# A change to a kernel

A Trainium2 kernel in raw Bass. Each change is traced through the code before it is run; then its result is given, and at the end why.

## The inputs

From the reference program:

~~~python
D_MODEL = 1024
BATCH = 1
SEQ = 512
DEPTH = 1
D_MIX = D_MODEL
HGRN_HEADS = 4
HGRN_HEAD_DIM = 128
D_HGRN = HGRN_HEADS * HGRN_HEAD_DIM
HGRN_CHUNK = 64
TMLP_GROUPS = 4
TMLP_GROUP_DIM = 128
D_TMLP = TMLP_GROUPS * TMLP_GROUP_DIM
TMLP_CHUNK = 128
D_IN = 4 * D_HGRN + 2 * D_TMLP
N_EXPERT_GROUPS = 4
EXPERTS_PER_GROUP = 8
N_EXPERTS = N_EXPERT_GROUPS * EXPERTS_PER_GROUP
TOP_K_IN_GROUP = 2
D_EXPERT = 256
RMS_EPS = 1e-6
LN_EPS = 1e-5
F_FLOOR = 1e-30
kernel_name = "hybrid_hgrn2_tokenmlp_hmoe"
_drawn_inputs = setup_inputs
def setup_inputs(seed: int = 0) -> dict:
    key = jax.random.key(seed)
    ks = jax.random.split(key, 20)
    f32 = jnp.float32
    nrm = lambda k, shape, scale: jax.random.normal(k, shape, f32) * scale
    gain = lambda k, shape: 1.0 + 0.05 * jax.random.normal(k, shape, f32)
    P = TMLP_CHUNK
    return {
        "x": jax.random.normal(ks[0], (BATCH, SEQ, D_MODEL), f32),
        "lb_logits": nrm(ks[1], (DEPTH, D_HGRN), 0.5),
        "norm_mix": gain(ks[2], (DEPTH, D_MODEL)),
        "w_in": nrm(ks[3], (DEPTH, D_MODEL, D_IN), D_MODEL ** -0.5),
        "hgrn_norm": gain(ks[4], (DEPTH, HGRN_HEAD_DIM)),
        "tmlp_ln_g": gain(ks[5], (DEPTH, D_TMLP)),
        "tmlp_ln_b": nrm(ks[6], (DEPTH, D_TMLP), 0.02),
        "w_spatial": nrm(ks[7], (DEPTH, TMLP_GROUPS, P, P), 0.5 * P ** -0.5),
        "b_spatial": 1.0 + nrm(ks[8], (DEPTH, TMLP_GROUPS, P), 0.05),
        "w_out": nrm(ks[9], (DEPTH, D_MIX, D_MODEL), D_MIX ** -0.5),
        "norm_ffn": gain(ks[10], (DEPTH, D_MODEL)),
        "w_router_group": nrm(ks[11], (DEPTH, D_MODEL, N_EXPERT_GROUPS), D_MODEL ** -0.5),
        "w_router_expert": nrm(ks[12], (DEPTH, D_MODEL, N_EXPERTS), D_MODEL ** -0.5),
        "w_gate": nrm(ks[13], (DEPTH, N_EXPERTS, D_MODEL, D_EXPERT), D_MODEL ** -0.5),
        "w_up": nrm(ks[14], (DEPTH, N_EXPERTS, D_MODEL, D_EXPERT), D_MODEL ** -0.5),
        "w_down": nrm(ks[15], (DEPTH, N_EXPERTS, D_EXPERT, D_MODEL), D_EXPERT ** -0.5),
        "norm_final": gain(ks[16], (D_MODEL,)),
    }
def setup_inputs(seed=0):
    import zlib
    import numpy as np
    out = dict(_drawn_inputs(seed))
    spreads = {}
    factors = {'tmlp_ln_g': 2.734, 'tmlp_ln_b': 5.56}
    for name, (base, spread) in spreads.items():
        noise = np.random.default_rng([zlib.crc32(name.encode()), seed]).standard_normal(out[name].shape)
        drawn = base * np.exp(spread * noise) if base else spread * noise
        out[name] = __import__('jax').numpy.asarray(drawn.astype(out[name].dtype))
    for name, factor in factors.items():
        out[name] = (out[name] * factor).astype(out[name].dtype)
    return out
~~~

## The kernel

This version passes the check below. Parts that the changes do not touch are left out, as marked.

~~~python
from contextlib import ExitStack
import concourse.bass as bass
from concourse import mybir
ALU = mybir.AluOpType
ACT = mybir.ActivationFunctionType
AX = mybir.AxisListType.X
F32 = mybir.dt.float32
F32R = mybir.dt.float32r
BF16 = mybir.dt.bfloat16
I32 = mybir.dt.int32
U32 = mybir.dt.uint32
P = 128
RMS_EPS = 1e-6
LN_EPS = 1e-5
F_FLOOR = 1e-30
SLOTS = 64
EMPTY = 4096
LOWEST = -3.0e38
def hybrid_trunk(nc, x, norm_mix, w_in, hgrn_norm, ln_g, ln_b, w_spatial, b_spatial, w_out,
                 norm_ffn, w_rg, w_re, w_gate, w_up, w_down, norm_final, out):
    T, D = x.shape
    NT, KD = T // P, D // P
    G = w_spatial.shape[0]
    C = w_spatial.shape[1]
    NG = w_rg.shape[1]
    NE = w_re.shape[1]
    EPG = NE // NG
    F = w_gate.shape[2]
    KF = F // P
    NL = NG + NE
    HALF = D // 2
    UNIT = 2 * P
    PAIRS = NE // 2
    ROUNDS = T // SLOTS
    LEVELS = C.bit_length() - 1
    assert G * C == HALF and C == P and F == 2 * P and NT == 4 and SLOTS * 2 == P
    assert w_in.shape[1] == 6 * HALF and PAIRS % 2 == 0
    expert_rows = nc.dram_tensor("expert_rows", (2 * T, D), F32, kind="Internal").ap()
    w_in_v = w_in.rearrange("(p k) e -> p k e", k=KD)
    w_out_v = w_out.rearrange("(p k) e -> p k e", k=KD)
    with ExitStack() as ctx:
        def sb(name, shape, dt=F32):
            return ctx.enter_context(nc.sbuf_tensor(name, shape, dt))
        def sem(name):
            return ctx.enter_context(nc.semaphore(name))
# ... lines 46 to 48 left out
        def at(name, first, shape, dt=F32):
            return nc.alloc_sbuf_tensor_at(name, shape, dt, offset=arena_at + 4 * first)
# ... lines 51 to 88 left out
        SPARE = 2
# ... lines 90 to 95 left out
        er = [er_sb[:, t] for t in range(NT)]
        ident = sb("ident", [P, P])
        ones_b = sb("ones_b", [P, P], BF16)
        before_b = sb("before_b", [P, P], BF16)
        level_mask = sb("level_mask", [P, LEVELS, C])
        gain_mix = sb("gain_mix", [P, KD])
        gnorm = sb("gnorm", [P, C])
        ws_raw = sb("ws_raw", [P, G, C])
        wsT = sb("wsT", [P, G, C])
        bs_raw = sb("bs_raw", [G, C])
        bsT = sb("bsT", [P, G])
        gain_ffn = sb("gain_ffn", [P, D])
        wr_g = sb("wr_g", [P, KD, NG])
# ... lines 109 to 123 left out
        def rt(half, *shape):
            n = 1
            for d in shape:
                n *= d
            v = rt_flat[:, rt_used[half]:rt_used[half] + n]
            rt_used[half] += n
            assert rt_used[half] <= (half + 1) * G * T
            if len(shape) == 2:
                return v.rearrange("p (a b) -> p a b", a=shape[0])
            if len(shape) == 3:
                return v.rearrange("p (a b c) -> p a b c", a=shape[0], b=shape[1])
            return v
# ... lines 136 to 168 left out
        bank = ctx.enter_context(nc.psum_tensor("bank", [P, 8, HALF], F32))
# ... lines 170 to 173 left out
        w_hi_ready = sem("w_hi_ready")
        w_lo_ready = sem("w_lo_ready")
        s_const = sem("const_made")
        s_cstep = sem("const_step")
        warm = sem("warm_value")
# ... lines 179 to 185 left out
        hT_hi = sem("hT_hi")
        hT_lo = sem("hT_lo")
        wsT_done = sem("wsT_done")
        wsT_ready = sem("wsT_ready")
        z_done = sem("z_done")
        z_out = sem("z_out")
# ... lines 192 to 270 left out
        SMALL = 8
        COL = [1, 0, 5, 2, 3, 4]
        UNITS_IN, UNITS = 12, 16
        NZ = 2 * NT + 8 * NT
        K_AT, UPDATE_AT, HEADS_AT = 33, 35, 37
        LOGIT_BANK = [4, 6, 5, 4]
        O_BANK, MIX_BANK = [7, 3, 4, 5], [6, 0, 1, 2]
        LEVEL_AT = [2 * NT + 1 + 3 * n for n in range(LEVELS + 1)]
        Z_BANKS = 3
        def more_steps(eng):
            return eng.value_load(steps[0:1, 0:1], min_val=0, max_val=(ROUNDS - 1) * PAIRS // 2)
        def double_steps(eng):
            return more_steps(eng) + PAIRS // 2
        def z_count(blk, t):
            return blk * NT + t + 1 if blk < 2 else 2 * NT + (blk - 2) * 2 * NT + NT + t + 1
        def unit_done(u):
            return 2 * (u + 1) if u < 4 else 2 * NT + (u - 3) * NT
        def pair_w(w, q):
            return w[q * 2:q * 2 + 2] if isinstance(q, int) else w[bass.ds(q * 2, 2)]
        def load_gate_up(sp, b, q):
            for g, w in enumerate((w_gate, w_up)):
                sp.dma_start(wgu[b][:, :, g, :],
                             pair_w(w, q).rearrange("e (p k) f -> p e (k f)", k=KD)).then_inc(wgu_loaded[b], 16)
        def load_down(sp, b, q):
            sp.dma_start(wd[b], pair_w(w_down, q).rearrange("e (p k) d -> p e (k d)", k=KF))\
              .then_inc(wd_loaded[b], 16)
        @block.sync
        def _(sp):
            for t in range(NT):
                sp.dma_start(x_sb[:, t, :], x[t * P:(t + 1) * P, :]).then_inc(s_x[t], 16)
            loads = [(ws_raw[:, :, :], w_spatial.rearrange("g t s -> t g s")),
                     (bs_raw[:, :], b_spatial),
                     (gnorm[:, :], hgrn_norm.unsqueeze(0).to_broadcast([P, C])),
                     (lng[:, :], ln_g.unsqueeze(0).to_broadcast([P, HALF])),
# ... lines 305 to 309 left out
            for u in range(UNITS):
# ... lines 311 to 315 left out
                if u >= 2:
                    sp.wait_ge(w_lo_ready, u - 1)
                sp.dma_start(w_raw[:, u % 2], src).then_inc(raw_loaded[u % 2], 16)
                if u == 1:
# ... lines 320 to 332 left out
            def next_gate_up(b, n, pair):
                sp.wait_ge(gu_done, n)
                load_gate_up(sp, b, pair)
            def next_down(b, n, pair):
                sp.wait_ge(down_done, n)
                load_down(sp, b, pair)
# ... lines 339 to 365 left out
        def _(pool):
            made = [0]
            def step(ins):
                made[0] += 1
                ins.then_inc(s_cstep, 1)
                pool.wait_ge(s_cstep, made[0])
            step(pool.memset(ident[:, :], 0.0))
            pool.affine_select(out=ident[:, :], in_=ident[:, :], compare_op=ALU.not_equal, fill=1.0, base=0,
                               pattern=[[-1, P]], channel_multiplier=1).then_inc(s_const, 1)
            pool.wait_ge(w_hi_ready, 1)
            pool.tensor_tensor(w_lo[:, 0], w_raw[:, 0], w_hi[:, 0].bitcast(F32), ALU.subtract).then_inc(w_lo_ready, 1)
            pool.wait_ge(s_small, 16 * SMALL)
            pool.affine_select(out=ws_raw[:, :, :], in_=ws_raw[:, :, :], compare_op=ALU.is_ge, fill=0.0, base=0,
                               pattern=[[0, G], [-1, C]], channel_multiplier=1).then_inc(s_const, 1)
            step(pool.memset(level_mask[:, :, :], 0.0))
            for n in range(LEVELS):
# ... lines 382 to 387 left out
                last = pool.affine_select(out=right, in_=right, compare_op=ALU.is_ge, fill=0.0, base=h - 1,
                                          pattern=[[2 * h, nb], [0, h]], channel_multiplier=-1)
            last.then_inc(s_const, 1)
            step(pool.memset(ones_b[:, :], 1.0))
            pool.affine_select(out=before_b[:, :], in_=ones_b[:, :], compare_op=ALU.is_gt, fill=0.0, base=0,
                               pattern=[[1, P]], channel_multiplier=-1).then_inc(s_const, 1)
            step(pool.iota(iota_i[:, :], pattern=[[1, P]], base=0, channel_multiplier=0))
            pool.tensor_copy(iota_e[:, :], iota_i[:, 0:NE])
            pool.tensor_copy(iota_s[:, :], iota_i[:, :])
            step(pool.iota(row_i[:, :, :], pattern=[[2 * P, NT], [1, 2]], base=-EMPTY, channel_multiplier=2))
            pool.tensor_copy(row_f[:, :, :], row_i[:, :, :])
            pool.tensor_scalar(first_w[:, :], iota_i[:, 0:NG], -1.0, float(NG), ALU.mult, ALU.add)
            pool.tensor_scalar(limits[:, :], iota_i[:, 0:ROUNDS], float(SLOTS), 0.0, ALU.mult, ALU.add)
            pool.tensor_copy(wr[:, :, 0:NG], wr_g[:, :, :])
            pool.tensor_copy(wr[:, :, NG:NL], wr_e[:, :, :]).then_inc(s_const, 1)
            pool.wait_ge(ln_norm, NT)
            for t in range(NT):
                step(pool.tensor_tensor(v_tok[:, t, :], v_tok[:, t, :], lng[:, :], ALU.mult))
                pool.tensor_tensor(v_tok[:, t, :], v_tok[:, t, :], lnb[:, :], ALU.add).then_inc(vn_ready, 1)
            for t in range(NT):
                pool.wait_ge(z_out, z_count(4, t))
                gt = y_sb[:, t, 0:HALF].rearrange("p (h v) -> p h v", h=G)
                pool.tensor_tensor(gt, gt, gnorm[:, :].unsqueeze(1).to_broadcast([P, G, C]), ALU.mult)\
                    .then_inc(gg_ready, 1)
            for t in range(NT):
                pool.wait_ge(part_ready[0], t + 1)
                pool.wait_ge(h2T_done, t + 1)
                pool.tensor_tensor(h2[:, t, :], h2[:, t, :], h2_part[0][:, t, :], ALU.subtract)\
                    .then_inc(rest_ready, 1)
            for t in range(NT):
                pool.wait_ge(part_ready[1], t + 1)
                pool.wait_ge(rest_ready, t + 1)
                pool.tensor_tensor(h2_part[2][:, t, :], h2[:, t, :], h2_part[1][:, t, :], ALU.subtract)\
                    .then_inc(part_ready[2], 1)
            pool.wait_ge(steps_ready, 1)
            extra = more_steps(pool)
            n_double = extra + PAIRS // 2
            def scatter(b, step_n, limit):
                pool.wait_ge(yo_a, step_n + 1)
                pool.wait_ge(yo_d, step_n + 1)
                src = tab[:, step_n:step_n + 1] if isinstance(step_n, int) else tab[:, bass.ds(step_n, 1)]
                pool.tensor_copy(cur[:, b:b + 1], src).then_inc(cur_ready, 1)
                pool.wait_ge(cur_ready, step_n + 1)
                pool.indirect_dma_start(
                    expert_rows, bass.IndirectOffsetOnAxis(ap=cur[:, b:b + 1], axis=0), yo[b], None,
                    bounds_check=limit(), oob_is_err=False).then_inc(scattered[b], 16)
            pool.wait_ge(tab_ready, 1)
            scatter(0, 0, lambda: 2 * T - 1)
            with pool.If(extra > 0):
                pool.wait_ge(tab_ready, ROUNDS)
            with pool.Fori(1, n_double) as m:
                scatter(1, m * 2 - 1, lambda: pool.snap(m + (2 * T - 1)))
                scatter(0, m * 2, lambda: pool.snap(m + 2 * T))
            scatter(1, n_double * 2 - 1, lambda: pool.snap(n_double + (2 * T - 1)))
            pool.wait_ge(fin_loaded, 16)
            for t in range(2):
                pool.wait_ge(f_scaled, t + 1)
                pool.tensor_tensor(out_sb[:, t, :], out_sb[:, t, :], gain_fin, ALU.mult).then_inc(f_out, 1)
        @block.scalar
        def _(act):
            act.dma_start(gain_mix[:, :], norm_mix.rearrange("(p k) -> p k", k=KD)).then_inc(s_gain, 16)
            act.wait_ge(warm, 1)
            act.activation(stat_f[:, :, 0], stat_f[:, :, 1], ACT.Sqrt)
            for t in range(NT):
                act.wait_ge(s_x[t], 16)
                act.activation(junk[:, t, :], x_sb[:, t, :], ACT.Square, accum_out=stat_x[:, t, 0:1]).then_inc(x_ss, 1)
            act.wait_ge(x_ms, 1)
            act.activation(stat_x[:, :, 2], stat_x[:, :, 1], ACT.Sqrt).then_inc(x_sd, 1)
            def split_high(u):
                act.wait_ge(raw_loaded[u % 2], 16 * (u // 2 + 1))
                if u >= UNITS_IN + 2:
                    act.wait_ge(wo_done, NT * (u - UNITS_IN - 1))
                elif u >= 2:
                    act.wait_ge(z_done, unit_done(u - 2))
                act.activation(w_hi[:, u % 2], w_raw[:, u % 2], ACT.Copy).then_inc(w_hi_ready, 1)
            for t in range(2):
                act.wait_ge(x_rs, 1)
                act.activation(y_sb[:, t, :], x_sb[:, t, :], ACT.Copy, scale=stat_x[:, t, 3:4]).then_inc(xn_act, 1)
            act.wait_ge(s_gain, 16)
            for k in range(KD):
                if k == 2:
                    split_high(0)
                act.wait_ge(xT_done, k + 1)
                act.activation(hi_T[:, k, :], bank[:, k, :], ACT.Copy, scale=gain_mix[:, k:k + 1])\
                   .then_inc(hT_hi, 1)
            act.wait_ge(wsT_done, 1)
            act.activation(wsT[:, :, :].rearrange("p g t -> p (g t)"), bank[:, 5, :], ACT.Copy)
            act.activation(bsT[:, :], bank[:, 6, 0:G], ACT.Copy).then_inc(wsT_ready, 1)
            def k_by_token():
                for h in range(G):
                    act.wait_ge(kt_done, h + 1)
                    act.activation(k_tok[:, h].rearrange("p c k -> p (c k)"), bank[:, 5 + h % 2, :], ACT.Copy)\
                       .then_inc(kt_ready, 1)
            def head_norms():
                for h in range(G):
                    act.wait_ge(o_done, h + 1)
                    if h >= 2:
                        act.wait_ge(o_ms, h - 1)
                    act.activation(squares[:, h % 2, :], bank[:, O_BANK[h], :], ACT.Square).then_inc(o_sq, 1)
                act.wait_ge(o_ms, G + 1)
                act.activation(o_r[:, :, :], o_ss[:, :, :], ACT.Sqrt).then_inc(o_sd, 1)
            split_high(1)
            for u in range(UNITS_IN):
                blk = u // 2
                if u >= 1:
                    split_high(u + 1)
                if blk == 4 and u % 2 == 0:
                    act.wait_ge(bn_done, 1)
                    act.activation(ln_r[:, :], bn2[:, :, 1], ACT.Sqrt).then_inc(ln_sd, 1)
                for n in range(2 if blk < 2 else NT):
                    j = unit_done(u - 1) + n
                    act.wait_ge(z_done, j + 1)
                    if blk < 2:
                        act.activation((fT, qT)[blk][:, j % NT, :], bank[:, j % Z_BANKS, :],
                                       (ACT.Sigmoid, ACT.Silu)[blk]).then_inc(z_out, 1)
                    else:
                        c0 = (u % 2) * UNIT
                        dst = [v_tok[:, n, c0:c0 + UNIT], i_tok[:, n, c0:c0 + UNIT], y_sb[:, n, c0:c0 + UNIT],
                               y_sb[:, n, HALF + c0:HALF + c0 + UNIT]][blk - 2]
                        act.activation(dst, bank[:, j % Z_BANKS, 0:UNIT],
                                       (ACT.Gelu, ACT.Copy, ACT.Silu, ACT.Gelu)[blk - 2]).then_inc(z_out, 1)
                    if j == K_AT:
                        k_by_token()
                    if j == HEADS_AT:
                        head_norms()
            split_high(UNITS_IN + 1)
            for t in range(NT):
                act.wait_ge(yT_done, t + 1)
                act.activation(hi_T[:, :, t * P:(t + 1) * P],
                               bank[:, 2 * (t % 2):2 * (t % 2) + 2, :].rearrange("p a (k t) -> p (a k) t", t=P),
                               ACT.Copy).then_inc(yT_hi, 1)
            split_high(UNITS_IN + 2)
            split_high(UNITS_IN + 3)
            def mean_square(t):
                act.wait_ge(x2_ready, 3 * NT + t + 1)
                act.activation(junk[:, t, :], x_sb[:, t, :], ACT.Square, accum_out=stat_2[:, t, 0:1]).then_inc(x2_ss, 1)
                act.wait_ge(x2_ms, t + 1)
                act.activation(stat_2[:, t, 2:3], stat_2[:, t, 1:2], ACT.Sqrt).then_inc(x2_sd, 1)
            def h2T_out(t):
                act.wait_ge(h2T_done, t + 1)
                act.activation(hT[:, 0:4, t * P:(t + 1) * P],
                               bank[:, 2 * (t % 2), :].rearrange("p (k t) -> p k t", k=4), ACT.Copy).then_inc(h2T_a, 1)
            def part(n, t):
                act.wait_ge(rest_ready if n else h2_ready, t + 1)
                act.activation(h2_part[n][:, t, :], h2[:, t, :], ACT.Copy).then_inc(part_ready[n], 1)
            def logits_T_out(t):
                act.wait_ge(logit_done, t + 1)
                act.activation(logits_T[:, t * P:(t + 1) * P], bank[0:NL, LOGIT_BANK[t], 0:P], ACT.Copy)\
                   .then_inc(logits_T_ready, 1)
            act.activation(stat_x[:, :, 2], stat_x[:, :, 1], ACT.Sqrt)
            mean_square(0)
            mean_square(1)
            part(0, 0)
            mean_square(2)
            h2T_out(0)
            mean_square(3)
            h2T_out(1)
            part(0, 1)
            h2T_out(2)
            part(0, 2)
            h2T_out(3)
            part(0, 3)
            logits_T_out(0)
            logits_T_out(1)
            part(1, 0)
            logits_T_out(2)
            logits_T_out(3)
            for t in range(1, NT):
                part(1, t)
            act.wait_ge(h2_ready, NT)
            act.dma_start(gain_fin, norm_final.unsqueeze(0).to_broadcast([P, D])).then_inc(fin_loaded, 16)
            act.wait_ge(r_dve, 1)
            act.activation(g_exp, g_exp, ACT.Exp).then_inc(r_act, 1)
            act.wait_ge(r_dve, 2)
            act.activation(egap, gap, ACT.Exp).then_inc(r_act, 1)
            act.wait_ge(steps_ready, 1)
            n_double = double_steps(act)
            def gathered_T(n):
                act.wait_ge(hgT_done, n)
                act.activation(hgT[:, 0:4, :], bank[:, 3, :].rearrange("p (k s) -> p k s", k=4), ACT.Copy)\
                   .then_inc(hgT_a, 1)
            def silu(n):
                act.wait_ge(gu_done, n)
                act.activation(silu_g, bank[:, 0, 0:F], ACT.Silu).then_inc(silu_done, 1)
            def hidden_T(n):
                act.wait_ge(hidT_done, n)
                act.activation(hidT, bank[:, 5, 0:F].rearrange("p (k s) -> p k s", k=KF), ACT.Copy)\
                   .then_inc(hidT_ready, 1)
            def rows_out(b, n, uses):
                act.wait_ge(down_done, n)
                if uses is not None:
                    act.wait_ge(scattered[b], uses)
                act.activation(yo[b][:, 0:HALF], bank[:, 1, :], ACT.Copy).then_inc(yo_a, 1)
            gathered_T(1)
            silu(1)
            gathered_T(2)
            hidden_T(1)
            silu(2)
            rows_out(0, 1, None)
            gathered_T(3)
            hidden_T(2)
            silu(3)
            rows_out(1, 2, None)
            gathered_T(4)
            hidden_T(3)
            with act.Fori(1, n_double - 1) as i:
                for b in (1, 0):
                    o = 1 if b else 2
                    silu(i * 2 + (o + 1))
                    rows_out(1 - b, i * 2 + o, i * 16)
                    gathered_T(i * 2 + (o + 2))
                    hidden_T(i * 2 + (o + 1))
            silu(n_double * 2)
            rows_out(0, n_double * 2 - 1, n_double * 16 - 16)
            hidden_T(n_double * 2)
            rows_out(1, n_double * 2, n_double * 16 - 16)
            def scale(t):
                act.wait_ge(f_rs, t + 1)
                act.activation(out_sb[:, t, :], x_sb[:, t, :], ACT.Copy, scale=stat_f[:, t, 3:4]).then_inc(f_scaled, 1)
            for t in range(NT):
                act.wait_ge(f_y, t + 1)
                act.activation(junk_last[:, t, :], x_sb[:, t, :], ACT.Square, accum_out=stat_f[:, t, 0:1])\
                   .then_inc(f_ss, 1)
                act.wait_ge(f_ms, t + 1)
                act.activation(stat_f[:, t, 2:3], stat_f[:, t, 1:2], ACT.Sqrt).then_inc(f_sd, 1)
                if t < 2:
                    scale(t)
        @block.vector
        def _(dve):
            n_link = [0]
            def link(ins):
                n_link[0] += 1
                ins.then_inc(s_dve, 1)
                dve.wait_ge(s_dve, n_link[0])
            dve.memset(stat_f[:, :, 1], 1.0).then_inc(warm, 1)
            dve.memset(tab[:, :], EMPTY)
            dve.wait_ge(x_ss, NT)
            dve.tensor_scalar(stat_x[:, :, 1], stat_x[:, :, 0], 1.0 / D, RMS_EPS, ALU.mult, ALU.add).then_inc(x_ms, 1)
            dve.wait_ge(x_sd, 1)
            dve.reciprocal(stat_x[:, :, 3], stat_x[:, :, 2]).then_inc(x_rs, 1)
            dve.wait_ge(x_rs, 1)
            for t in range(2, NT):
                dve.tensor_scalar(y_sb[:, t, :], x_sb[:, t, :], stat_x[:, t, 3:4], None, ALU.mult)\
                   .then_inc(xn_ready, 1)
            def split_low(u):
                dve.wait_ge(w_hi_ready, u + 1)
                dve.tensor_tensor(w_lo[:, u % 2], w_raw[:, u % 2], w_hi[:, u % 2].bitcast(F32), ALU.subtract)\
                   .then_inc(w_lo_ready, 1)
            for k in range(KD):
                dve.wait_ge(hT_hi, k + 1)
                dve.scalar_tensor_tensor(out=lo_T[:, k, :], in0=bank[:, k, :], scalar=gain_mix[:, k:k + 1],
                                         in1=hi_T[:, k, :].bitcast(F32), op0=ALU.mult, op1=ALU.subtract)\
                   .then_inc(hT_lo, 1)
            split_low(1)
            for h in range(G):
                if h >= 2:
                    split_low(h)
                dve.wait_ge(z_out, h + 1)
                dve.tensor_scalar(kT[:, h, :], fT[:, h, :], -1.0, 1.0, ALU.mult, ALU.add)
                dve.tensor_scalar(fT[:, h, :], fT[:, h, :], F_FLOOR, None, ALU.max).then_inc(fk_ready, 1)
            def merge(n, h):
                j = 1 << (n - 1)
                f = fT[:, h, :].rearrange("p (b two j) -> p b two j", two=2, j=j)
                dve.wait_ge(decayed, n * G + h + 1)
                dve.tensor_tensor(f[:, :, 1, j - 1], f[:, :, 1, j - 1], f[:, :, 0, j - 1],
                                  ALU.mult).then_inc(f_merged, 1)
            def level(n):
                for h in range(G):
                    u = n * G + h
                    dve.wait_ge(attn_done, u + 1)
                    src = bank[:, 5 + h % 2, :].rearrange("p (c t) -> p c t", c=NT)
                    if n == 0:
                        dve.wait_ge(s_const, 5)
                        dve.tensor_tensor(attn[:, h], src, ident[:, :].unsqueeze(1).to_broadcast([P, NT, C]),
                                          ALU.mult).then_inc(attn_kept, 1)
                        dve.wait_ge(fk_ready, G)
                        dve.tensor_tensor(qT[:, h, :], qT[:, h, :], fT[:, h, :], ALU.mult).then_inc(decayed, 1)
                        continue
                    dve.wait_ge(attn_kept, u - G + 1)
                    j = 1 << (n - 1)
                    mask = level_mask[:, n - 1, :].rearrange("p (b two j) -> p b two j", two=2, j=j)[:, :, 1, :]
                    dve.copy_predicated(
                        attn[:, h].rearrange("p c (b two j) -> p c b two j", two=2, j=j)[:, :, :, 1, :],
                        mask.unsqueeze(1).to_broadcast([P, NT, C // (2 * j), j]).bitcast(I32),
                        bank[:, 5 + h % 2, 0:T // 2].rearrange("p (c b j) -> p c b j", c=NT, j=j))\
                       .then_inc(attn_kept, 1)
                    q, k, f = (a[:, h, :].rearrange("p (b two j) -> p b two j", two=2, j=j) for a in (qT, kT, fT))
                    nb = T // (2 * j)
                    if n >= 2:
                        dve.wait_ge(f_merged, (n - 2) * G + h + 1)
                    dve.wait_ge(decayed, (n - 1) * G + h + 1)
                    dve.tensor_tensor(q[:, :, 1, :], q[:, :, 1, :],
                                      f[:, :, 0, j - 1:j].to_broadcast([P, nb, j]), ALU.mult)
                    dve.tensor_tensor(k[:, :, 0, :], k[:, :, 0, :],
                                      f[:, :, 1, j - 1:j].to_broadcast([P, nb, j]), ALU.mult).then_inc(decayed, 1)
                    if h >= 1:
                        merge(n, h - 1)
                if n >= 1:
                    merge(n, G - 1)
            split_low(4)
            split_low(5)
            level(0)
            level(1)
            split_low(6)
            for t in range(NT):
                dve.wait_ge(z_out, z_count(2, t))
                for g in range(G):
                    last = dve.bn_stats(bn6[:, t, g, :], v_tok[:, t, g * C:(g + 1) * C])
                link(last)
                for g in range(G):
                    last = dve.bn_aggr(bn2[:, t * G + g, :], bn6[:, t, g, :])
            link(last)
            dve.tensor_scalar(bn2[:, :, 1], bn2[:, :, 1], LN_EPS, None, ALU.add).then_inc(bn_done, 1)
            level(2)
            split_low(7)
            level(3)
            split_low(8)
            level(4)
            level(5)
            split_low(9)
            dve.wait_ge(ln_sd, 1)
            link(dve.reciprocal(ln_r[:, :], ln_r[:, :]))
            for t in range(NT):
                for g in range(G):
                    n = t * G + g
                    last = dve.tensor_scalar(v_tok[:, t, g * C:(g + 1) * C], v_tok[:, t, g * C:(g + 1) * C],
                                             bn2[:, n, 0:1], ln_r[:, n:n + 1], ALU.subtract, ALU.mult)
# ... lines 715 to 747 left out
            dve.wait_ge(z_out, NZ)
            dve.wait_ge(wsT_ready, 1)
            for g in range(G):
                dve.wait_ge(mixed_done, g + 1)
                u = y_sb[:, :, HALF + g * C:HALF + (g + 1) * C]
                dve.scalar_tensor_tensor(out=u, in0=bank[:, MIX_BANK[g], :].rearrange("p (n c) -> p n c", n=NT),
                                         scalar=bsT[:, g:g + 1], in1=u, op0=ALU.add, op1=ALU.mult)\
                   .then_inc(y_ready, 1)
            def residual(u, t):
                v = NT * u + t
                cols = x_sb[:, t, u * UNIT:(u + 1) * UNIT]
                dve.wait_ge(wo_done, v + 1)
                dve.tensor_tensor(cols, cols, bank[:, 5 + v % 3, 0:UNIT], ALU.add).then_inc(x2_ready, 1)
# ... lines 761 to 772 left out
            def norm_sum(t):
                dve.wait_ge(x2_ss, t + 1)
                dve.tensor_scalar(stat_2[:, t, 1:2], stat_2[:, t, 0:1], 1.0 / D, RMS_EPS, ALU.mult, ALU.add)\
                   .then_inc(x2_ms, 1)
            def norm_scale(t):
                dve.wait_ge(x2_sd, t + 1)
                link(dve.reciprocal(stat_2[:, t, 3:4], stat_2[:, t, 2:3]))
                dve.scalar_tensor_tensor(out=h2[:, t, :], in0=x_sb[:, t, :], scalar=stat_2[:, t, 3:4],
                                         in1=gain_ffn[:, :], op0=ALU.mult, op1=ALU.mult).then_inc(h2_ready, 1)
            def h2T_out(t):
                dve.wait_ge(h2T_done, t + 1)
                dve.tensor_copy(hT[:, 4:8, t * P:(t + 1) * P],
                                bank[:, 2 * (t % 2) + 1, :].rearrange("p (k t) -> p k t", k=4)).then_inc(h2T_d, 1)
            LAST = UNITS - UNITS_IN - 1
# ... lines 787 to 844 left out
            def slots_of(c):
                dve.tensor_scalar(round_rank, rank, float(-c * SLOTS), None, ALU.add).then_inc(s_dve, 1)
                n_link[0] += 1
                dve.wait_ge(s_dve, n_link[0])
                dve.tensor_tensor(in_round[:, c % 2, :, :],
                                  iota_s[:, 0:SLOTS].unsqueeze(1).to_broadcast([P, NT * 2, SLOTS]),
                                  round_rank.unsqueeze(2).to_broadcast([P, NT * 2, SLOTS]), ALU.is_equal)\
                   .then_inc(round_ready, 1)
            def later_slots_of(c):
                dve.tensor_scalar(round_rank, rank, float(-c * SLOTS), None, ALU.add).then_inc(later_step, 1)
                dve.wait_ge(later_step, c)
                dve.tensor_tensor(in_round[:, c % 2, :, :],
                                  iota_s[:, 0:SLOTS].unsqueeze(1).to_broadcast([P, NT * 2, SLOTS]),
                                  round_rank.unsqueeze(2).to_broadcast([P, NT * 2, SLOTS]), ALU.is_equal)\
                   .then_inc(round_ready, 1)
            def table_of(c):
                dve.wait_ge(slots_done, c + 1)
                dve.tensor_scalar(tab[:, c * PAIRS:(c + 1) * PAIRS], bank[:, 6 + c % 2, 0:PAIRS],
                                  float(EMPTY), None, ALU.add).then_inc(tab_ready, 1)
            def place_tokens(n):
                dve.tensor_tensor(fills[:, :, :], iota_s[:, :].unsqueeze(1).to_broadcast([P, NT * 2, P]),
                                  slot_no[:, :].unsqueeze(2).to_broadcast([P, NT * 2, P]), ALU.is_equal)\
                   .then_inc(fills_ready, 1)
                dve.wait_ge(fills_ready, n)
            def merge_choices(b, n):
                by_choice = fills[:, :, :].rearrange("p (t j) s -> p t j s", j=2)
                dve.tensor_tensor(slot_of[:, b], by_choice[:, :, 0, :], by_choice[:, :, 1, :], ALU.add)\
                   .then_inc(slot_of_ready, 1)
                dve.tensor_scalar(slot_no[:, :], slot_no[:, :], float(-P), None, ALU.add).then_inc(slot_no_moved, 1)
                dve.wait_ge(slot_of_ready, n)
                dve.wait_ge(slot_no_moved, n)
            def slots_filled(b, n):
                place_tokens(n)
                merge_choices(b, n)
            def gathered_T(n):
                dve.wait_ge(hgT_done, n)
                dve.tensor_copy(hgT[:, 4:8, :], bank[:, 4, :].rearrange("p (k s) -> p k s", k=4)).then_inc(hgT_d, 1)
# ... lines 882 to 903 left out
            table_of(0)
            slots_filled(0, 3)
            dve.wait_ge(steps_ready, 1)
            extra = more_steps(dve)
            with dve.If(extra > 0):
                for c in range(1, ROUNDS):
                    later_slots_of(c)
                    table_of(c)
            n_double = extra + PAIRS // 2
            def hidden(n):
                dve.wait_ge(silu_done, n)
                dve.tensor_tensor(hid, silu_g, bank[:, 0, F:2 * F], ALU.mult).then_inc(hid_ready, 1)
            def rows_out(b, n, uses):
                dve.wait_ge(down_done, n)
                if uses is not None:
                    dve.wait_ge(scattered[b], uses)
                dve.tensor_copy(yo[b][:, HALF:D], bank[:, 2, :]).then_inc(yo_d, 1)
            hidden(1)
            gathered_T(2)
            slots_filled(1, 4)
            hidden(2)
            rows_out(0, 1, None)
            gathered_T(3)
            slots_filled(0, 5)
            hidden(3)
            rows_out(1, 2, None)
            gathered_T(4)
            slots_filled(1, 6)
            with dve.Fori(1, n_double - 1) as i:
                for b in (1, 0):
                    o = 1 if b else 2
                    hidden(i * 2 + (o + 1))
                    rows_out(1 - b, i * 2 + o, i * 16)
                    gathered_T(i * 2 + (o + 2))
                    slots_filled(1 - b, i * 2 + (o + 4))
            hidden(n_double * 2)
            rows_out(0, n_double * 2 - 1, n_double * 16 - 16)
            rows_out(1, n_double * 2, n_double * 16 - 16)
            def combine(t):
                dve.wait_ge(er_loaded[2 * t], 16)
                link(dve.scalar_tensor_tensor(out=x_sb[:, t, :], in0=er[t][:, 0, :], scalar=w_top[:, 0, t:t + 1],
                                              in1=x_sb[:, t, :], op0=ALU.mult, op1=ALU.add))
                dve.wait_ge(er_loaded[2 * t + 1], 16)
                dve.scalar_tensor_tensor(out=x_sb[:, t, :], in0=er[t][:, 1, :], scalar=w_top[:, 1, t:t + 1],
                                         in1=x_sb[:, t, :], op0=ALU.mult, op1=ALU.add).then_inc(f_y, 1)
            def last_norm(t):
                dve.wait_ge(f_ss, t + 1)
                dve.tensor_scalar(stat_f[:, t, 1:2], stat_f[:, t, 0:1], 1.0 / D, RMS_EPS, ALU.mult, ALU.add)\
                   .then_inc(f_ms, 1)
                dve.wait_ge(f_sd, t + 1)
                if t < 2:
                    dve.reciprocal(stat_f[:, t, 3:4], stat_f[:, t, 2:3]).then_inc(f_rs, 1)
                    return
                link(dve.reciprocal(stat_f[:, t, 3:4], stat_f[:, t, 2:3]))
                dve.scalar_tensor_tensor(out=out_sb[:, t, :], in0=x_sb[:, t, :], scalar=stat_f[:, t, 3:4],
                                         in1=gain_fin, op0=ALU.mult, op1=ALU.mult).then_inc(f_last, 1)
            dve.wait_ge(fin_loaded, 16)
            combine(0)
            for t in range(1, NT):
                combine(t)
                last_norm(t - 1)
            last_norm(NT - 1)
        @block.tensor
        def _(pe):
            def transposes(dst, src_of, n, done):
                for a in range(n):
                    last = pe.transpose(dst(a), src_of(a), ident[:, :])
                last.then_inc(done, 1)
            pe.wait_ge(s_const, 1)
            pe.wait_ge(xn_act, 2)
            pe.wait_ge(xn_ready, 2)
            for k in range(KD):
                transposes(lambda t: bank[:, k, t * P:(t + 1) * P], lambda t: y_sb[:, t, k:D:KD], NT, xT_done)
            pe.wait_ge(hT_lo, KD)
            pe.wait_ge(s_const, 2)
            for g in range(G):
                pe.transpose(bank[:, 5, g * C:(g + 1) * C], ws_raw[:, g, :], ident[:, :])
            pe.transpose(bank[:, 6, 0:G], bs_raw[:, :], ident[0:G, 0:G]).then_inc(wsT_done, 1)
            def scores(n):
                for h in range(G):
                    u = n * G + h
                    if u < 2:
                        pe.wait_ge(wsT_ready, 1)
                    else:
                        pe.wait_ge(attn_kept, u - 1)
                    if n == 0:
                        pe.wait_ge(z_out, G + h + 1)
                        pe.wait_ge(fk_ready, h + 1)
                    else:
                        pe.wait_ge(decayed, u - G + 1)
                    for c in range(NT):
                        k_c, q_c = kT[:, h, c * C:(c + 1) * C], qT[:, h, c * C:(c + 1) * C]
                        if n == 0:
                            last = pe.matmul(bank[:, 5 + h % 2, c * C:(c + 1) * C], k_c, q_c, start=True, stop=True)
                        else:
                            j = 1 << (n - 1)
                            last = pe.matmul(bank[:, 5 + h % 2, c * C // 2:(c + 1) * C // 2]
                                             .rearrange("p (b j) -> p b j", j=j), k_c,
                                             q_c.rearrange("p (b two j) -> p b two j", two=2, j=j)[:, :, 1, :],
                                             start=True, stop=True)
                    last.then_inc(attn_done, 1)
            def product(dst, left, right):
                parts = [(0, 0), (0, 1), (1, 0)]
                for k in range(KD):
                    for n, (a, b) in enumerate(parts):
                        last = pe.matmul(dst, left[a](k), right[b](k), start=(k == 0 and n == 0),
                                         stop=(k == KD - 1 and n == 2))
                return last
            def tokens(t):
                return [lambda k: hi_T[:, k, t * P:(t + 1) * P], lambda k: lo_T[:, k, t * P:(t + 1) * P]]
            def unit(u):
                return [lambda k: w_hi[:, u % 2, k, :], lambda k: w_lo[:, u % 2, k, :]]
            def k_by_token():
                for h in range(G):
                    pe.wait_ge(decayed, LEVELS * G + h + 1)
                    if h < 2:
                        pe.wait_ge(attn_kept, (LEVELS + 1) * G)
                    else:
                        pe.wait_ge(kt_ready, h - 1)
                    transposes(lambda c: bank[:, 5 + h % 2, c * C:(c + 1) * C],
                               lambda c: kT[:, h, c * C:(c + 1) * C], NT, kt_done)
            def updates():
                pe.wait_ge(kt_ready, G)
                for h in range(G):
                    if h >= 2:
                        pe.wait_ge(state_ready, h - 1)
                    for c in range(NT - 1):
                        last = pe.matmul(bank[:, 5 + h % 2, c * C:(c + 1) * C], k_tok[:, h, c, :],
                                         i_tok[:, c, h * C:(h + 1) * C], start=True, stop=True)
                    last.then_inc(upd_done, 1)
            def heads():
                for h in range(G):
                    pe.wait_ge(state_ready, h + 1)
                    for c in range(NT):
                        cols = bank[:, O_BANK[h], c * C:(c + 1) * C]
                        last = pe.matmul(cols, attn[:, h, c, :], i_tok[:, c, h * C:(h + 1) * C],
                                         start=True, stop=(c == 0))
                        if c:
                            last = pe.matmul(cols, qT[:, h, c * C:(c + 1) * C], states[:, h, c - 1, :],
                                             start=False, stop=True)
                    last.then_inc(o_done, 1)
            def mix(g):
                pe.matmul(bank[:, MIX_BANK[g], :].rearrange("p (n c) -> p n c", n=NT), wsT[:, g, :],
                          v_tok[:, :, g * C:(g + 1) * C], start=True, stop=True).then_inc(mixed_done, 1)
            pe.wait_ge(hT_lo, KD)
            for u in range(UNITS_IN):
                pe.wait_ge(w_lo_ready, u + 1)
                for n in range(2 if u < 4 else NT):
                    j = unit_done(u - 1) + n
                    if j >= Z_BANKS:
                        pe.wait_ge(z_out, j - Z_BANKS + 1)
                    if u < 4:
                        cols = slice(n * P, (n + 1) * P)
                        last = product(bank[:, j % Z_BANKS, :],
                                       [lambda k: w_hi[:, u % 2, k, cols], lambda k: w_lo[:, u % 2, k, cols]],
                                       [lambda k: hi_T[:, k, :], lambda k: lo_T[:, k, :]])
                    else:
                        last = product(bank[:, j % Z_BANKS, 0:UNIT], tokens(n), unit(u))
                    last.then_inc(z_done, 1)
                    if j in LEVEL_AT:
                        scores(LEVEL_AT.index(j))
                    if j == K_AT:
                        k_by_token()
                    if j == UPDATE_AT:
                        updates()
                    if j == HEADS_AT:
                        heads()
                        pe.wait_ge(vn_ready, NT)
                        mix(0)
            pe.wait_ge(z_out, NZ)
            for g in range(1, G):
                mix(g)
            def width_first(src, t, read_a, read_b, done):
                if t >= 2:
                    pe.wait_ge(read_a, t - 1)
                    pe.wait_ge(read_b, t - 1)
                transposes(lambda k: bank[:, 2 * (t % 2) + k // 4, (k % 4) * P:(k % 4 + 1) * P],
                           lambda k: src[:, t, k:D:KD], KD, done)
            def project(u, t):
                v = NT * u + t
                if v >= 3:
                    pe.wait_ge(x2_ready, v - 2)
                pe.wait_ge(yT_lo, t + 1)
                pe.wait_ge(w_lo_ready, UNITS_IN + u + 1)
                product(bank[:, 5 + v % 3, 0:UNIT], tokens(t), unit(u)).then_inc(wo_done, 1)
            def h2_T(t):
                pe.wait_ge(h2_ready, t + 1)
                width_first(h2, t, h2T_a, h2T_d, h2T_done)
            def route(t):
                pe.wait_ge(h2T_a, t + 1)
                pe.wait_ge(h2T_d, t + 1)
                if t == 3:
                    pe.wait_ge(logits_T_ready, 1)
                for k in range(KD):
                    last = pe.matmul(bank[0:NL, LOGIT_BANK[t], 0:P], wr[:, k, :], hT[:, k, t * P:(t + 1) * P],
                                     start=(k == 0), stop=(k == KD - 1))
                last.then_inc(logit_done, 1)
            def logits_by_token(t):
                pe.wait_ge(logits_T_ready, t + 1)
                pe.transpose(bank[:, 7, t * NL:(t + 1) * NL], logits_T[:, t * P:(t + 1) * P], ident[0:NL, 0:NL])\
                  .then_inc(logit_back, 1)
            pe.wait_ge(y_ready, G)
            width_first(y_sb, 0, yT_hi, yT_lo, yT_done)
            width_first(y_sb, 1, yT_hi, yT_lo, yT_done)
            project(0, 0)
            width_first(y_sb, 2, yT_hi, yT_lo, yT_done)
            project(0, 1)
            width_first(y_sb, 3, yT_hi, yT_lo, yT_done)
            project(0, 2)
            project(0, 3)
            for v in range(NT, NT * (UNITS - UNITS_IN) - 1):
                project(v // NT, v % NT)
            h2_T(0)
            project(UNITS - UNITS_IN - 1, NT - 1)
            h2_T(1)
            route(0)
            h2_T(2)
            route(1)
            h2_T(3)
            route(2)
            route(3)
            for t in range(NT):
                logits_by_token(t)
            pe.wait_ge(rank_ops, 1)
            for t in range(NT + 1):
                cols = bank[:, 5, t * NE:(t + 1) * NE]
                for s in range(min(t + 1, NT)):
                    last = pe.matmul(cols, before_b[:, :] if s == t else ones_b[:, :], hot_b[:, s, :],
                                     start=(s == 0), stop=(s == min(t, NT - 1)))
            last.then_inc(rank_done, 1)
            def slot_rows(c):
                pe.wait_ge(round_ready, c + 1)
                if c >= 2:
                    pe.wait_ge(tab_ready, c - 1)
                for n in range(2 * NT):
                    for parity in range(2):
                        last = pe.matmul(bank[parity * SLOTS:(parity + 1) * SLOTS, 6 + c % 2, 0:PAIRS],
                                         in_round[:, c % 2, n, :], deal[:, n, parity, :],
                                         start=(n == 0), stop=(n == 2 * NT - 1))
                last.then_inc(slots_done, 1)
            def gathered_T(b, n):
                pe.wait_ge(slot_of_ready, n)
                for k in range(KD):
                    for t in range(NT):
                        for p, part in enumerate(h2_part):
                            last = pe.matmul(bank[:, 3 + k // 4, (k % 4) * P:(k % 4 + 1) * P], part[:, t, k:D:KD],
                                             slot_of[:, b, t, :], start=(t == 0 and p == 0),
                                             stop=(t == NT - 1 and p == 2))
                last.then_inc(hgT_done, 1)
            def gate_up(b, n, uses):
                pe.wait_ge(hgT_a, n)
                pe.wait_ge(hgT_d, n)
                pe.wait_ge(wgu_loaded[b], uses * 2)
                for k in range(KD):
                    for e in range(2):
                        w = wgu[b][:, e].rearrange("p g (k f) -> p g k f", k=KD)
                        last = pe.matmul(
                            bank[e * SLOTS:(e + 1) * SLOTS, 0, :].rearrange("p (g f) -> p g f", g=2),
                            hgT[:, k, e * SLOTS:(e + 1) * SLOTS], w[:, :, k, :],
                            start=(k == 0), stop=(k == KD - 1))
                last.then_inc(gu_done, 1)
            def hidden_T(n):
                pe.wait_ge(hid_ready, n)
                transposes(lambda k: bank[:, 5, k * P:(k + 1) * P], lambda k: hid[:, k:F:KF], KF, hidT_done)
# ... lines 1168 to 1228 left out
_INS = ["x", "norm_mix", "w_in", "hgrn_norm", "tmlp_ln_g", "tmlp_ln_b", "w_spatial", "b_spatial", "w_out",
        "norm_ffn", "w_router_group", "w_router_expert", "w_gate", "w_up", "w_down", "norm_final"]
def kernel(**inputs):
# ... lines 1232 to 1236 left out
    for name in _INS:
# ... lines 1238 to 1241 left out
        args.append(nc.dram_tensor(name + "_in", a.shape, F32, kind="ExternalInput").ap())
    out = nc.dram_tensor("out", arrays["x_in"].shape, F32, kind="ExternalOutput").ap()
# ... lines 1244 to 1247 left out
~~~

## The check

Each version is built for the chip and then run in the instruction-level simulator with its race detector on. The run must end, and the outputs must be finite and agree with the reference within bounds. A version can fail by a data race, a semaphore race, a deadlock, NaN or inf, wrong values, a read of memory that it has not written, or a refusal by the build. The simulator fills memory that was never written with NaN and refuses most reads of bytes that still belong to an earlier tile.

## Change 1, to the kernel above

~~~diff
--- before.py
+++ after.py
@@ -463,16 +463,12 @@
             for t in range(2):
                 act.wait_ge(x_rs, 1)
                 act.activation(y_sb[:, t, :], x_sb[:, t, :], ACT.Copy, scale=stat_x[:, t, 3:4]).then_inc(xn_act, 1)
+            split_high(0)
             act.wait_ge(s_gain, 16)
             for k in range(KD):
-                if k == 2:
-                    split_high(0)
                 act.wait_ge(xT_done, k + 1)
                 act.activation(hi_T[:, k, :], bank[:, k, :], ACT.Copy, scale=gain_mix[:, k:k + 1])\
                    .then_inc(hT_hi, 1)
-            act.wait_ge(wsT_done, 1)
-            act.activation(wsT[:, :, :].rearrange("p g t -> p (g t)"), bank[:, 5, :], ACT.Copy)
-            act.activation(bsT[:, :], bank[:, 6, 0:G], ACT.Copy).then_inc(wsT_ready, 1)
             def k_by_token():
                 for h in range(G):
                     act.wait_ge(kt_done, h + 1)
@@ -500,6 +496,10 @@
                     if blk < 2:
                         act.activation((fT, qT)[blk][:, j % NT, :], bank[:, j % Z_BANKS, :],
                                        (ACT.Sigmoid, ACT.Silu)[blk]).then_inc(z_out, 1)
+                        if j == 1:
+                            act.wait_ge(wsT_done, 1)
+                            act.activation(wsT[:, :, :].rearrange("p g t -> p (g t)"), bank[:, 5, :], ACT.Copy)
+                            act.activation(bsT[:, :], bank[:, 6, 0:G], ACT.Copy).then_inc(wsT_ready, 1)
                     else:
                         c0 = (u % 2) * UNIT
                         dst = [v_tok[:, n, c0:c0 + UNIT], i_tok[:, n, c0:c0 + UNIT], y_sb[:, n, c0:c0 + UNIT],
@@ -974,11 +974,11 @@
             pe.wait_ge(xn_ready, 2)
             for k in range(KD):
                 transposes(lambda t: bank[:, k, t * P:(t + 1) * P], lambda t: y_sb[:, t, k:D:KD], NT, xT_done)
-            pe.wait_ge(hT_lo, KD)
-            pe.wait_ge(s_const, 2)
-            for g in range(G):
-                pe.transpose(bank[:, 5, g * C:(g + 1) * C], ws_raw[:, g, :], ident[:, :])
-            pe.transpose(bank[:, 6, 0:G], bs_raw[:, :], ident[0:G, 0:G]).then_inc(wsT_done, 1)
+            def mixing_weights():
+                pe.wait_ge(s_const, 2)
+                for g in range(G):
+                    pe.transpose(bank[:, 5, g * C:(g + 1) * C], ws_raw[:, g, :], ident[:, :])
+                pe.transpose(bank[:, 6, 0:G], bs_raw[:, :], ident[0:G, 0:G]).then_inc(wsT_done, 1)
             def scores(n):
                 for h in range(G):
                     u = n * G + h
@@ -1060,6 +1060,8 @@
                     else:
                         last = product(bank[:, j % Z_BANKS, 0:UNIT], tokens(n), unit(u))
                     last.then_inc(z_done, 1)
+                    if j == 1:
+                        mixing_weights()
                     if j in LEVEL_AT:
                         scores(LEVEL_AT.index(j))
                     if j == K_AT:
~~~

### Trace

1. Hunks in order.
   - ACT, first hunk: `split_high(0)` moves from the `k == 2` trip to a place before `act.wait_ge(s_gain, 16)`. It touches `raw_loaded[0]`, `w_raw[:, 0]`, `w_hi[:, 0]` and `w_hi_ready`. The same hunk removes `act.wait_ge(wsT_done, 1)` and the two copies into `wsT` and `bsT` (banks 5 and 6, `wsT_ready`).
   - ACT, second hunk: that wait and those copies reappear in the block loop after the activation of `j == 1`.
   - PE, first hunk: `pe.wait_ge(hT_lo, KD)` and `pe.wait_ge(s_const, 2)`, with the five transposes, leave the straight-line code; the transposes and the second wait become `mixing_weights()`.
   - PE, second hunk: `mixing_weights()` is called after the product of `j == 1`.

2. Early `split_high(0)`. It waits `raw_loaded[0] >= 16`, since `16 * (0 // 2 + 1)` is 16; for u = 0 neither extra wait applies. The load comes from `sp.dma_start(w_raw[:, u % 2], src)`, and the printed wait in front of it is only for `u >= 2`. Could `w_hi[:, 0]` share bytes with something still being read? The allocation is left out. The old place ran after `xT_done >= 2`, while transposes for k = 2 to 7 could still be reading `y_sb`, so `y_sb` gained no protection from the old place. The two printed `y_sb` activations come before it on ACT, and `x_sb` is used later as the residual. No cycle either: ACT waits for a DMA that needs nothing from ACT among the printed lines. This move closes on those lines.

3. Banks 5 and 6 at the new time. The prior occupants are the x transposes `bank[:, k, ...]` for k = 5 and 6, read by ACT (`hT_hi`) and DVE (`hT_lo`). Does PE still wait for those readers after losing one `pe.wait_ge(hT_lo, KD)`? A second `pe.wait_ge(hT_lo, KD)` stands before `for u in range(UNITS_IN)`, and DVE increments `hT_lo` only after `dve.wait_ge(hT_hi, k + 1)`. Both readers are done for all eight banks. Products in the loop use `j % Z_BANKS`, banks 0 to 2. The next writer of banks 5 and 6 is `scores(0)` at `LEVEL_AT[0] = 2 * 4 + 1 = 9`; its u = 0 and u = 1 trips wait `wsT_ready >= 1`, which follows both ACT copies. No bank collision here.

4. Operands of `mixing_weights()`. `ws_raw` is masked on Pool after `pool.wait_ge(s_small, 16 * SMALL)`, and that instruction makes `s_const` 2, so PE's wait covers the mask and the loaded `bs_raw`. `ident` made `s_const` 1 earlier. Readers of `wsT` are `mix(g)` from j = 37, far behind `wsT_ready`, which `scores(0)` waits for on PE. DVE's `bsT` read follows `dve.wait_ge(wsT_ready, 1)`. These are closed.

5. Deadlock around j = 0 to 3. PE at u = 0 waits `w_lo_ready >= 1`, finishes j = 0 and j = 1 (`z_done` 2), then waits `s_const >= 2`, then raises `wsT_done`. ACT has run `split_high(1)`, takes `z_done` 1 and 2, then waits `wsT_done` 1. Pool needs `w_hi_ready` 1 and the small loads to get to `s_const` 2; `split_high(0)` has raised the first. PE then waits `w_lo_ready >= 2` for u = 1, fed by DVE's `split_low(1)`, which needs `w_hi_ready` 2. ACT at u = 1 runs `split_high(2)`, waiting `z_done >= unit_done(0) = 2` and the reload of slot 0. At j = 3 PE waits `z_out >= 1`, given by j = 0. No cycle. Middle trip u = 6 and last trip u = 11 keep their old waits: for u = 6, `split_high(7)` waits `unit_done(5)`; for u = 11, `split_high(12)` waits `unit_done(10)`.

6. What went with the removed waits? List the early increments of `w_lo_ready`. The first is on Pool:
   `pool.tensor_tensor(w_lo[:, 0], ... ALU.subtract).then_inc(w_lo_ready, 1)` after `pool.wait_ge(w_hi_ready, 1)`.
   The second is on DVE: `split_low(1)` after `dve.wait_ge(w_hi_ready, 2)`. Two engines raise one counter, and the consumers read it as "unit u's low part is done": PE's `pe.wait_ge(w_lo_ready, u + 1)` and SP's `sp.wait_ge(w_lo_ready, u - 1)`. Does anything order Pool's increment before DVE's?

7. Before the change: Pool issues the subtract, then waits `s_small`, then the `ws_raw` select raises `s_const` to 2. Pool's order puts the subtract's increment earlier; the Trainium skill calls the Pool queue strict FIFO per core, and an instruction completes when all eight cores are done. PE waited `s_const >= 2` before `wsT_done`; ACT waited `wsT_done` before `split_high(1)`; that raised `w_hi_ready` to 2; DVE's `split_low(1)` waited for it. The chain was Pool, PE, ACT, DVE, so `w_lo_ready` went to 1 by Pool and only then to 2 by DVE.

8. After the change: ACT leaves the k loop after `xT_done` 8 and goes straight to `split_high(1)`, whose only printed wait is `raw_loaded[1] >= 16`. `wsT_done` now comes later, at j = 1. DVE's `split_low(1)` follows `hT_lo` 8 and `w_hi_ready` 2. On this path the facts from Pool are only `s_const` 1, through PE's wait before the x transposes, and that increment precedes Pool's subtract. Does moving `split_high(0)` earlier restore an order? It lets Pool start earlier, but nobody waits on its end before `split_low(1)`. SP's load of u = 1 skips the `u >= 2` wait; lines 311 to 315 are left out and are not guessed at.

9. Values on the bad interleaving. With `w_hi_ready` at 2 and Pool still inside its subtract, DVE raises `w_lo_ready` from 0 to 1. PE's u = 0 wait for 1 passes and `w_lo[:, 0]` is read while Pool writes it. SP's u = 2 wait for `u - 1 = 1` also passes and overwrites `w_raw[:, 0]` while Pool reads it. Both are consequences of one wait that two unordered increments can meet. Pool's head start may make the numbers come out right, but no semaphore supports that order. Later units are all raised by DVE.

10. Weighing. The bank reuse, the new `wsT` timing and progress hold. The lost chain of step 7 leaves `w_lo_ready` raised by Pool and DVE in either order, on every run regardless of timing, and the data hazards on `w_lo[:, 0]` and `w_raw[:, 0]` stem from it. The race detector is expected to report the semaphore first. A remaining chance of passing lies in an unseen wait in the left-out SP lines.

Verdict before the run: it fails with a semaphore race (chance of passing: 8 in 100).

### Result

The version failed with a semaphore race.

~~~text
SemaphoreRace: DVE (I-808) increments semaphore 109:w_lo_ready from 1 to 2 and is not ordered after SP (I-89)'s wait for it >= 1, which can be met by Pool (I-236) (incremented it to 1) and also by this update: on hardware the wait may pass after either.
~~~

## Trying a fix

Steps 6 to 9 found it: DVE's I-808 is `split_low(1)`, Pool's I-236 the `w_lo[:, 0]` subtract, and SP's I-89 the unit 2 wait for `w_lo_ready` >= 1. DVE must wait for Pool's count before adding its own, which protects SP and PE alike.

~~~diff
--- before.py
+++ after.py
@@ -639,4 +639,5 @@
                                          in1=hi_T[:, k, :].bitcast(F32), op0=ALU.mult, op1=ALU.subtract)\
                    .then_inc(hT_lo, 1)
+            dve.wait_ge(w_lo_ready, 1)
             split_low(1)
             for h in range(G):
~~~

Only Pool can supply the first count, so DVE's step from 1 to 2 now follows the increment that SP and PE counted, and both slot 0 hazards close with it. Pool's subtract waits only for `w_hi_ready` 1 and its earlier constants, so no cycle arises. No count or buffer is added. The remaining risk is a second ordering that the removed chain through `wsT_done` supplied to left-out lines, or shared bytes in the left-out allocation. Chance of passing: 88 in 100.

The patched version passed the check.

The run confirms that the patched version passes every check, though it was not run on a chip. The added wait cures the fault: DVE adds its count only after Pool's. It gives up only an overlap, of `split_low(1)` with the end of Pool's subtract, which the kernel before the change did not have either. All of the change stays.

## Why change 1 failed

What decides the case is the rule that the message states: a wait for a count must not be open to a second update that is not ordered after it. Ordering after the increment that the wait counted is enough too. Before the change, the `wsT_done` wait in front of `split_high(1)` gave that order.

A chip could be harmed: engines order themselves by semaphores alone (Trainium skill, The Big Picture). If DVE came first, SP could refill `w_raw[:, 0]` while Pool reads it, and PE could read an unfinished `w_lo[:, 0]` (not run). Timing may often hide this.

The trace in hindsight. The trace's verdict was right. One phrase is off: step 9 lays both overlaps to "one wait", but `w_lo[:, 0]` is exposed by PE's wait for 1 and `w_raw[:, 0]` by SP's, two waits on one counter. Steps 7 and 8 decided it, with the chain before the change and its loss after it. Step 9 had the very SP wait that the message names. Recounted numbers hold: `unit_done(0)` is 2, `LEVEL_AT[0]` is 9. The patched version's added wait closes both overlaps. The doubt in steps 8 and 10 about the left-out SP lines is settled: nothing there orders the pair.

To carry over. When a wait is moved or removed on one engine, follow what it ordered through other engines. Then check each wait on a semaphore that two engines raise: an increment that the wait does not count must be ordered after the wait, or after the increments that it counts.
